# A change to a kernel

A Trainium2 kernel in raw Bass. Each change is traced through the code before it is run; then its result is given, and at the end why.

## The inputs

From the reference program:

~~~python
D_MODEL = 2048
BATCH = 1
SEQ = 512
DEPTH = 1
DEC_BATCH = 1
DEC_SEQ = 32
PAST_LEN = 128
CHUNK = 64
Q_BLOCK = 128
EPS = 1e-6
NEG_INF = -1e30
N_MOD = 6
MLA_HEADS = 8
QK_NOPE = 128
QK_ROPE = 64
V_HEAD = 128
KV_LORA = 512
ROPE_THETA = 10000.0
FOX_HEADS = 8
FOX_HEAD_DIM = 128
FORGET_BIAS_INIT = 2.0
PEER_HEADS = 8
N_KEYS = 128
N_EXPERTS = N_KEYS * N_KEYS
PEER_QDIM = 256
PEER_TOPK = 16
PEER_BLOCK = 128
MLA_Q_COLS = MLA_HEADS * (QK_NOPE + QK_ROPE)
FOX_COLS = FOX_HEADS * FOX_HEAD_DIM
SPLIT_0 = MLA_Q_COLS
SPLIT_1 = SPLIT_0 + KV_LORA
SPLIT_2 = SPLIT_1 + QK_ROPE
SPLIT_3 = SPLIT_2 + 3 * FOX_COLS
SPLIT_4 = SPLIT_3 + FOX_HEADS
SPLIT_5 = SPLIT_4 + D_MODEL
IN_COLS = SPLIT_5 + D_MODEL
kernel_name = "mla_fox_peer_streaming_encoder_step"
_drawn_inputs = setup_inputs
def setup_inputs(seed: int = 0) -> dict:
    key = jax.random.key(seed)
    ks = jax.random.split(key, 32)
    nrm = lambda k, shape, sc: jax.random.normal(k, shape, jnp.float32) * sc
    d = D_MODEL
    return {
        'x_prompt': nrm(ks[0], (BATCH, SEQ, d), 1.0),
        'x_sample': nrm(ks[1], (DEC_BATCH, DEC_SEQ, d), 1.0),
        'c_prompt': nrm(ks[2], (BATCH, d), 1.0),
        'c_sample': nrm(ks[3], (DEC_BATCH, d), 1.0),
        'cache_mla_latent': nrm(ks[4], (DEPTH, DEC_BATCH, PAST_LEN, KV_LORA), 1.0),
        'cache_mla_krope': nrm(ks[5], (DEPTH, DEC_BATCH, PAST_LEN, QK_ROPE), 1.0),
        'cache_fox_k': nrm(ks[6], (DEPTH, DEC_BATCH, PAST_LEN, FOX_HEADS, FOX_HEAD_DIM), 1.0),
        'cache_fox_v': nrm(ks[7], (DEPTH, DEC_BATCH, PAST_LEN, FOX_HEADS, FOX_HEAD_DIM), 1.0),
        'cache_fox_logf': jax.nn.log_sigmoid(nrm(ks[8], (DEPTH, DEC_BATCH, PAST_LEN, FOX_HEADS), 1.0) + FORGET_BIAS_INIT),
        'w_ada': nrm(ks[9], (DEPTH, d, N_MOD * d), 0.5 * d ** -0.5),
        'b_ada': nrm(ks[10], (DEPTH, N_MOD * d), 0.02),
        'norm1_g': 1.0 + nrm(ks[11], (DEPTH, d), 0.02),
        'w_in': nrm(ks[12], (DEPTH, d, IN_COLS), d ** -0.5),
        'fox_fbias': FORGET_BIAS_INIT + nrm(ks[13], (DEPTH, FOX_HEADS), 0.5),
        'kv_norm_g': 1.0 + nrm(ks[14], (DEPTH, KV_LORA), 0.02),
        'w_ukv': nrm(ks[15], (DEPTH, KV_LORA, MLA_HEADS * (QK_NOPE + V_HEAD)), KV_LORA ** -0.5),
        'w_o_mla': nrm(ks[16], (DEPTH, MLA_HEADS * V_HEAD, d), (MLA_HEADS * V_HEAD) ** -0.5),
        'w_o_fox': nrm(ks[17], (DEPTH, FOX_COLS, d), FOX_COLS ** -0.5),
        'w_out': nrm(ks[18], (DEPTH, d, d), d ** -0.5),
        'norm2_g': 1.0 + nrm(ks[19], (DEPTH, d), 0.02),
        'peer_wq': nrm(ks[20], (DEPTH, d, PEER_HEADS * PEER_QDIM), d ** -0.5),
        'peer_keys1': nrm(ks[21], (DEPTH, N_KEYS, PEER_QDIM // 2), (PEER_QDIM // 2) ** -0.5),
        'peer_keys2': nrm(ks[22], (DEPTH, N_KEYS, PEER_QDIM // 2), (PEER_QDIM // 2) ** -0.5),
        'peer_u': nrm(ks[23], (DEPTH, N_EXPERTS, d), d ** -0.5),
        'peer_v': nrm(ks[24], (DEPTH, N_EXPERTS, d), 1.0),
        'final_g': 1.0 + nrm(ks[25], (d,), 0.02),
    }
def setup_inputs(seed=0):
    import zlib
    import numpy as np
    out = dict(_drawn_inputs(seed))
    spreads = {}
    factors = {'cache_mla_krope': 2.912,
     'cache_fox_logf': 20.399,
     'norm1_g': 2.987,
     'kv_norm_g': 2.995,
     'final_g': 7.396,
     'norm2_g': 2.872}
    for name, (base, spread) in spreads.items():
        noise = np.random.default_rng([zlib.crc32(name.encode()), seed]).standard_normal(out[name].shape)
        drawn = base * np.exp(spread * noise) if base else spread * noise
        out[name] = __import__('jax').numpy.asarray(drawn.astype(out[name].dtype))
    for name, factor in factors.items():
        out[name] = (out[name] * factor).astype(out[name].dtype)
    return out
~~~

## The kernel

This version passes the check below. Parts that the changes do not touch are left out, as marked.

~~~python
import numpy as np
import concourse.bass as bass
from concourse import mybir
from contextlib import ExitStack
D, TP, TS, PAST = 2048, 512, 32, 128
T = TP + TS
P = 128
KC = D // P
NH, HD, ROPE, LORA = 8, 128, 64, 512
NKEY = T + PAST
QT = TP // P
NT = QT + 1
WG = (2 * P, 2 * P + TS)
CG = (0, 2 * P, T)
KHALF = NKEY // 2
CHUNK = 64
EPS = 1e-6
NEG = -1e30
SC_MLA = float(HD + ROPE) ** -0.5
SC_FOX = float(HD) ** -0.5
PH, NK, TOPK = 8, 128, 16
SLOTS = PH * TOPK
RING = 4
FB = 8
GR = 4
HB = 6
N_MOD = 6 * KC
ADA_A = 2 * KC
CKV, KRF, FOXV, MLAV = 4, 1, 8, 2
B_CKV = ADA_A
B_KRF = B_CKV + CKV
B_MLAV = B_KRF + KRF
B_MLA = B_MLAV + MLAV
B_FOXV = B_MLA + 4 * NH
B_FOX = B_FOXV + FOXV
B_MERGE = B_FOX + 4 * NH
B_OUT = B_MERGE + 4 * KC
B_WQ = B_OUT + 2 * KC
B_UT = B_WQ + KC
DN = 2
TD = DN * P
NB = B_UT + NK * NK // P
GT = ((0, 1), (2, 3, 4))
KT = ((0, 1), (0, 1, 2, 3, 4, 5))
SEQ, AT, UNIT = list(range(ADA_A)), {}, {}
def place(g, kind, j, b):
    AT[g, kind, j] = len(SEQ)
    SEQ.append(b)
def unit(*key):
    UNIT[key] = len(UNIT)
# ... lines 51 to 100 left out
S_UT = len(SEQ)
MG = KC * WG[1] + 4 * WG[1]
SC_AT = (((2, 0), (2, 128)), ((2, 0), (3, 0), (4, 0)))
SC_W = ((128, 256), (384, 512, TS + PAST))
PR_AT = ((0, 128), (0, 384, 896))
PR_W = 384 + 512 + TS + PAST
def head(g, i, fox=False):
    return 2 * NH * g + (NH if fox else 0) + i
def turns(a):
    return a if a < 2 * NH else 2 * a - 2 * NH
def rows(t):
    return P if t < QT else TS
def const_layout():
    names = [("ident", P), ("stack", P), ("band", TP), ("mask_mla", P), ("mask_fox", P), ("iota", TOPK),
             ("cos", T), ("sin", T), ("ones", P), ("token", NT)]
    at, out = 0, {}
    for n, w in names:
        out[n] = (at, w)
        at += w
    return out, at
def build(nc, wstream, x_t, c_t, c_rows, b_ada, g1, g2, kvg, final_g, fbias, lat_cache, kr_cache, kf_cache, vf_cache,
          logf_cache, keys, peer_u, peer_v, aug_ones, consts, outs):
    F32, U32 = mybir.dt.float32, mybir.dt.uint32
    ACT, ALU, AX = mybir.ActivationFunctionType, mybir.AluOpType, mybir.AxisListType
    (y_p, y_s, lat_p, kr_p, kf_p, vf_p, lf_p, lat_s, kr_s, kf_s, vf_s, lf_s) = outs
    clay, cw = const_layout()
    aug_q_dram = nc.dram_tensor("aug_q", (NH, 2, T), F32).ap()
    kT_dram = nc.dram_tensor("kT_dram", (NH, P, WG[0]), F32).ap()
    x2_dram = nc.dram_tensor("x2_dram", (2, P, D), F32).ap()
    dots_dram = nc.dram_tensor("dots_dram", (NK * NK, TD), F32).ap()
    aug_k_dram = nc.dram_tensor("aug_k", (NH, 2, NKEY), F32).ap()
    with ExitStack() as ctx:
        def sb(name, shape, dt=F32):
            return ctx.enter_context(nc.sbuf_tensor(name, shape, dt))
        def sem(name):
            return ctx.enter_context(nc.semaphore(name))
        ring = sb("ring", [P, RING, D])
        first = sb("first", [P, GR * D])
        hg = [first[:, 0:2 * D].rearrange("p (k t) -> p k t", k=KC), sb("h_last", [P, KC, WG[1]])]
        og = [first[:, 2 * D:4 * D].rearrange("p (k t) -> p k t", k=KC), sb("o_last", [P, KC, WG[1]])]
        offs = {}
        at = 0
# ... lines 143 to 148 left out
        def area(name, w, p=P, off=0):
            return arena[0:p, offs[name] + off:offs[name] + off + w]
# ... lines 151 to 157 left out
        rope_x = area("misc", WG[1], ROPE, WG[1])
        rope_r = area("misc", WG[1], ROPE, 2 * WG[1])
        aug_q = [area("misc", WG[1], 2), area("latT", WG[1], 2, NH * PAST)]
        aug_k = [area("misc", NKEY, 2, WG[1]), area("latT", NKEY, 2, NH * PAST + WG[1])]
        prob = area("prob", PR_W)
        probT = area("probT", 512 + 448)
        ktok = area("ktok", 3 * HD).rearrange("p (t d) -> p t d", t=3)
        kA = area("kA", 2 * WG[0]).rearrange("p (b t) -> p b t", b=2)
        fT = area("prob", WG[1], NH)
        F_W = WG[1] + PAST
        frow = area("probT", 2 * F_W, NH).rearrange("p (r t) -> p r t", r=2)
        merged = [arena[:, 0:KC * w].rearrange("p (k t) -> p k t", k=KC) for w in WG]
        sg = arena[:, KC * WG[1]:MG].rearrange("p (n t) -> p n t", n=4)
        late = sb("late", [P, 3 * D])
        crow = late[:, 0:2 * D].rearrange("p (g n) -> p g n", g=2)
        h2_acc = [late[:, t * D:(t + 1) * D] for t in range(2)]
        g2b = late[:, 2 * D:3 * D]
        fgb = sb("fgb", [P, D])
        sq_junk = arena[:, 2 * D:3 * D]
        h2_s = arena[:, 0:D]
        acc_s = arena[:, D:2 * D]
        h_last, o_last = (x.rearrange("p k t -> p (k t)") for x in (hg[1], og[1]))
        x2_tok = {2: h_last[:, 0:D], 3: h_last[:, D:2 * D], QT: o_last[:, 0:D]}
        g2b_s = o_last[:, D:2 * D]
        slots = [first[:, r * D:(r + 1) * D] for r in range(GR)] + [ring[:, r, :] for r in range(RING)]
        NC = TOPK * TOPK
        class Routing:
            def __init__(self, nt, width):
                at = [0]
                def route(w, pat, dt=None, **kw):
                    x = arena[:, at[0]:at[0] + w]
                    at[0] += w
                    assert at[0] <= offs["latT"]
                    return (x if dt is None else x.bitcast(dt)).rearrange(pat, **kw)
                nl = 2 * nt
                self.q = route(2 * width, "p (b t) -> p b t", b=2)
                self.s_head = route(HB * nl * NK, "p (b t s n) -> p b t s n", b=HB, t=nt, s=2)
                self.s_rest = route(nl * NK, "p (t s n) -> p t s n", t=nt, s=2)
                self.cand = route(nt * NC, "p (t n) -> p t n", t=nt)
                self.top_v = route(nl * TOPK, "p (t s k) -> p t s k", t=nt, s=2)
                self.top_i = route(nl * TOPK, "p (t s k) -> p t s k", U32, t=nt, s=2)
                self.top_if = route(nl * TOPK, "p (t s k) -> p t s k", t=nt, s=2)
                self.sel_f = route(2 * nt * TOPK, "p (s t k) -> p s t k", s=2, t=nt)
                self.sc_v = route(nt * TOPK, "p (t k) -> p t k", t=nt)
                self.ex_f = route(nt * TOPK, "p (t k) -> p t k", t=nt)
                self.sel = route(nt * TOPK, "p (t k) -> p t k", U32, t=nt)
                self.sel_a = route(nt * TOPK, "p (t k) -> p t k", U32, t=nt)
                self.sel_b = route(nt * TOPK, "p (t k) -> p t k", U32, t=nt)
                self.cand_rest = self.s_rest.rearrange("p t s n -> p t (s n)")
                self.hots = [x.rearrange("p t (k j) -> p t k j", k=TOPK) for x in (self.cand, self.cand_rest)]
# ... lines 208 to 212 left out
        kvgb = sb("kvgb", [P, LORA])
        keyT = sb("keyT", [P, 2, NK])
        cT = sb("cT", [P, KC, 2])
        bad = sb("bad", [P, N_MOD])
# ... lines 217 to 225 left out
        mrow = sb("mrow", [2, 4, P])
        got = sb("got", [P, 2, GR])
        stage = sb("stage", [P, 2, TD])
        prod = stage.rearrange("p a b -> p (a b)")[:, 0:512]
        part = sb("part", [P, 2, 4])
        msum = sb("msum", [P, 2, 2])
        SL = NT * SLOTS
        experts = sb("experts", [P, SL], U32)
        gates = sb("gates", [P, SL])
        at_dot = sb("at_dot", [P, DN * SLOTS], U32)
        wts = sb("wts", [P, QT * SLOTS + TS])
        gsum = sb("gsum", [P, NT * PH])
        quads = [ctx.enter_context(nc.psum_tensor(f"pq{i}", [P, D], F32)) for i in range(2)]
        pb = [quads[i // 4][:, (i % 4) * 512:(i % 4 + 1) * 512] for i in range(8)]
        w_in = [sem(f"w_in{r}") for r in range(RING)]
        w_used = [sem(f"w_used{r}") for r in range(RING)]
        small_in = sem("small_in")
        c_in, cst_in, bada_in = sem("c_in"), sem("cst_in"), sem("bada_in")
# ... lines 244 to 250 left out
        silu_ok = sem("silu_ok")
        ada_ok, row_ok, col_ps, col_ok = sem("ada_ok"), sem("row_ok"), sem("col_ps"), sem("col_ok")
        cf_ok, hn_ok, h_ok = sem("cf_ok"), sem("hn_ok"), sem("h_ok")
        tokm, v_ok, v_in = sem("tokm"), sem("v_ok"), sem("v_in")
        lat_ss, lat_rs, lat_rt, lat_ok = sem("lat_ss"), sem("lat_rs"), sem("lat_rt"), sem("lat_ok")
        latT_ps, latT_ok = sem("latT_ps"), sem("latT_ok")
        lat_out = sem("lat_out")
        v_out = sem("v_out")
        f_in, f_ps, f_z, f_l, logf_ok, cum_ps, frow_ok, aug_st = (sem("f_in"), sem("f_ps"), sem("f_z"), sem("f_l"), sem("logf_ok"),
                                                            sem("cum_ps"), sem("frow_ok"), sem("aug_st"))
        proj = sem("proj")
        proj_free = [sem(f"proj_free{b}") for b in range(2)]
        rope_in, rope_ok = sem("rope_in"), sem("rope_ok")
        krt_ps, krt_ok = sem("krt_ps"), sem("krt_ok")
        s_ok, mx_ok, exp_ok, prob_ok = sem("s_ok"), sem("mx_ok"), sem("exp_ok"), sem("prob_ok")
        pt_ps, pt_ok, pv_ok, o_ok = sem("pt_ps"), sem("pt_ok"), sem("pv_ok"), sem("o_ok")
        kA_st, kA_in = sem("kA_st"), [sem(f"kA_in{b}") for b in range(2)]
        aug_in = [sem(f"aug_in{b}") for b in range(2)]
        kt_ps, kt_ok, kt_out = sem("kt_ps"), sem("kt_ok"), sem("kt_out")
        mg_ps, sig_ok = sem("mg_ps"), sem("sig_ok")
        mg_free = [sem(f"mg_free{b}") for b in range(2)]
        q_ok, sc_ps, sc_ok = sem("q_ok"), sem("sc_ps"), sem("sc_ok")
        rt_used = sem("rt_used")
        smx_in, smx_ok, route_ok = sem("smx_in"), sem("smx_ok"), sem("route_ok")
        g_in = [sem(f"g_in{r}") for r in range(FB)]
        g_used = [sem(f"g_used{r}") for r in range(FB)]
        a_ps = sem("a_ps")
        a_free = [sem(f"a_free{j}") for j in range(2)]
        a_st = [sem(f"a_st{j}") for j in range(2)]
        ss_in = [sem(f"ss_in{j}") for j in range(2)]
        ss_free = [sem(f"ss_free{j}") for j in range(2)]
        s_clear = sem("s_clear")
        tok_ps, tok_ok, x2_out = sem("tok_ps"), sem("tok_ok"), sem("x2_out")
        dot_ok, gelu_ok = sem("dot_ok"), sem("gelu_ok")
        acc_ok, sum_ps, tail_ok = sem("acc_ok"), sem("sum_ps"), sem("tail_ok")
        y_pre, y_ss, y_rs, y_ok, y_rs2 = sem("y_pre"), sem("y_ss"), sem("y_rs"), sem("y_ok"), sem("y_rs2")
        y_out = sem("y_out")
        block = ctx.enter_context(nc.Block())
        NSMALL = 7
        A_PARTS = ((0, ADA_A // 4 - 2), (ADA_A // 4 - 2, ADA_A // 4))
        def later(i):
            return not isinstance(i, int) or i > 0
        def unit_done(key):
            return UNIT[key] + 1
        def unit_bank(key):
            return UNIT[key] % 2
        def unit_free(key):
            return UNIT[key] // 2
        NU = len(UNIT)
        QS, TRIPS = TS * SLOTS // P, NK // 4
        S_COL = QT * SLOTS
        T_H2S, T_FIN0, T_GELU_S = 8, 13, 22
        ORDER = ([("u", 0, c) for c in range(SLOTS)] + [("u", 1, c) for c in range(SLOTS)]
                 + [("v", 0, c) for c in range(SLOTS)] + [("x", 0, 0)]
                 + [("v", 1, c) for c in range(SLOTS // 2)] + [("u", QT, c) for c in range(QS)]
                 + [("v", 1, c) for c in range(SLOTS // 2, SLOTS)] + [("x", 1, 0)]
                 + [("v", QT, c) for c in range(QS)]
                 + [("v", t, c) for t in (2, 3) for c in range(SLOTS)])
        DENSE_END = 540
        TAIL = len(ORDER) - DN * SLOTS
        uses = [0] * (GR + RING)
        ENTRY = []
        for n, (kind, t, c) in enumerate(ORDER):
            slot = n % GR if n < DENSE_END else (n - DENSE_END) % (GR + RING)
            ENTRY.append((kind, t, c, slot, uses[slot]))
            uses[slot] += 1
        ACC = {2: 0, 3: 1}
        @block.sync
        def _(sp):
            for n, b in enumerate(SEQ):
                sp.wait_ge(w_used[n % RING], n // RING + 1)
                sp.dma_start(ring[:, n % RING, :], wstream[b]).then_inc(w_in[n % RING], 16)
            with sp.Fori(0, TRIPS) as i:
                for j in range(4):
                    n = S_UT + j
                    sp.wait_ge(w_used[n % RING], i + (n // RING + 1))
                    sp.dma_start(ring[:, n % RING, :], wstream[i * 4 + (B_UT + j)]).then_inc(w_in[n % RING], 16)
        @block.tensor
        def _(pe):
            def mm(out, lhsT, rhs, start=True, stop=True):
                return nc.tensor.matmul(out, lhsT, rhs, start=start, stop=stop)
            def tr(out, in_):
                p = in_.shape[0]
                return nc.tensor.transpose(out, in_, ident[0:p, 0:p])
            def blk(base, j, i=0, per=4):
                b = base + j
                pe.wait_ge(w_in[b % RING], 16 * (b // RING + 1) + 16 * (per // RING) * i)
                return b % RING
            def used(ins, slot):
                ins.then_inc(w_used[slot], 1)
            def ada_row(base, j, i, ps):
                s = blk(base, j, i)
                for k in range(KC):
                    last = mm(ps, cT[:, k, :], ring[:, s, k * P:(k + 1) * P], k == 0, k == KC - 1)
                last.then_inc(ada_ok, 1)
                pe.drain().then_inc(w_used[s], 1)
            def ada_cols(n, blocks, batch, ps):
                pe.wait_ge(row_ok, blocks)
                pe.wait_ge(col_ok, batch)
                for j in range(n):
                    last = mm(ps[:, 2 * j:2 * j + 2], mrow[:, j, :], ident[0:2, 0:2])
                last.then_inc(col_ps, 1)
            def sumsq():
                for hf in range(2):
                    mm(pb[hf][:, 0:WG[hf]], cn["ones"], rstd[:, CG[hf]:CG[hf + 1]]).then_inc(ssq_ok, 1)
# ... lines 356 to 365 left out
            def block_at(key):
                n = AT[key]
                pe.wait_ge(w_in[n % RING], 16 * (n // RING + 1))
                return n % RING
            def bank_for(key):
                pe.wait_ge(proj_free[unit_bank(key)], unit_free(key))
                return pb[unit_bank(key)]
            def project(key, s, off, m, src):
                ps = bank_for(key)
                for k in range(src.shape[1]):
                    last = mm(ps[0:m, 0:src.shape[2]], ring[:, s, off + k * m:off + (k + 1) * m], src[:, k, :],
                              k == 0, k == src.shape[1] - 1)
                last.then_inc(proj, 1)
            def evicted(key):
                pe.wait_ge(proj_free[unit_bank(key)], unit_free(key) + 1)
            def token_major(g, kind, c0):
                for c in range(4):
                    s = block_at((g, kind, c0 + c))
                    for kk in range(4):
# ... lines 385 to 387 left out
                        for i, t in enumerate(GT[g]):
                            m = rows(t)
                            last = mm(pb[2 + i][0:m, :], hg[g][:, k, i * P:i * P + m], ring[:, s, kk * 512:(kk + 1) * 512],
                                      k == 0, k == KC - 1)
                    used(last, s)
                pe.drain().then_inc(tokm, 1)
            def mla_values(g, n):
                s = block_at((g, "mlav", n))
                for t in KT[g]:
                    a, m = (t * P, rows(t)) if t < 5 else (T, P)
                    ps = bank_for((g, "v", n, t))
                    for k in range(4):
                        last = mm(ps[0:m, :], latT[:, k, a:a + m], ring[:, s, k * 512:(k + 1) * 512], k == 0, k == 3)
                    last.then_inc(proj, 1)
                pe.drain().then_inc(w_used[s], 1)
# ... lines 403 to 440 left out
            def proj_mla(g, i):
                s = block_at((g, "q", i))
                project((g, "q", i), s, 0, P, hg[g])
                pe.drain().then_inc(w_used[s], 1)
                s = block_at((g, "rkn", i))
                project((g, "r", i), s, 0, ROPE, hg[g])
                for c, keys_of in enumerate([latT[:, :, 0:WG[0]]] if g == 0 else [latT[:, :, 0:KHALF], latT[:, :, KHALF:NKEY]]):
                    project((g, "kn", i, c), s, KC * ROPE, P, keys_of)
                pe.drain().then_inc(w_used[s], 1)
            def score_place(g, i):
                t = GT[g][i]
                b, c = SC_AT[g][i]
                return rows(t), slice(i * P, i * P + rows(t)), pb[b][0:rows(t), c:c + SC_W[g][i]]
            def scores_mla(g, h):
                pe.wait_ge(rope_ok, 9 * g + h + 2)
                evicted((g, "r", h))
                evicted((g, "kn", h, 0))
                evicted((g, "kn", h, g))
                for i, t in enumerate(GT[g]):
                    m, q, ps = score_place(g, i)
                    ks = slice(0, SC_W[g][i]) if t < QT else slice(TP, NKEY)
                    mm(ps, qn[:, q], kn[:, ks], True, False)
                    last = mm(ps, qr[:, q], krT[:, ks], False, True)
                last.then_inc(s_ok, 1)
            def scores_fox(g, h):
# ... lines 466 to 475 left out
                for i, t in enumerate(GT[g]):
                    m, q, ps = score_place(g, i)
                    own = CG[g]
                    if t == QT:
                        parts = [(0, TS, kn[:, 2 * P:2 * P + TS], TP), (TS, TS + PAST, kf_past[:, h, :], T)]
                    else:
# ... lines 482 to 492 left out
                def pt(bank, col, i, kt, m=P, w=P):
                    return tr(pb[bank][0:w, col:col + m], prob[0:m, PR_AT[g][i] + kt:PR_AT[g][i] + kt + w])
# ... lines 495 to 520 left out
            def proj_fox(g, i):
                for kind in ("fq", "fk"):
                    s = block_at((g, kind, i))
                    project((g, kind, i), s, 0, P, hg[g])
                    pe.drain().then_inc(w_used[s], 1)
            def keys_out(g, h):
                for i, t in enumerate(GT[g]):
                    m = rows(t)
                    last = tr(pb[6][0:m, i * P:(i + 1) * P], kn[:, i * P:i * P + m])
                last.then_inc(kt_ps, 1)
            def mixers(g):
# ... lines 532 to 565 left out
                pe.wait_ge(o_ok, 2 * NH * (g + 1) + 1)
            def chain(out, slot, off, src, k0, n):
                for k in range(n):
                    last = mm(out, ring[:, slot, off + k * P:off + (k + 1) * P], src[:, k0 + k, :], k == 0, k == n - 1)
                return last
            def merge(g, j):
# ... lines 572 to 584 left out
            def unit(g, kind, j, src):
                s = block_at((g, kind, j))
                ps = bank_for((g, kind, j))
                for k in range(KC):
                    if kind == "wq" and j == 0:
                        pe.wait_ge(h_ok, KC * (g + 1) + k + 1)
                    last = mm(ps[:, 0:WG[g]], ring[:, s, k * P:(k + 1) * P], src[:, k, :], k == 0, k == KC - 1)
                last.then_inc(proj, 1)
                pe.drain().then_inc(w_used[s], 1)
            def scores(g, n):
                at = KC * g + n
                pe.wait_ge(q_ok, at + 1)
                pe.wait_ge(sc_ok, at - 1 + 1)
                for i, t in enumerate(GT[g]):
                    m = rows(t)
                    last = mm(pb[2 + n % 2][0:m, i * P:(i + 1) * P], routing[g].q[:, n % 2, i * P:i * P + m], keyT[:, n % 2, :])
                last.then_inc(sc_ps, 1)
            def gate2_rows(g):
                for k in range(KC):
                    c = 4 + k // 4
                    last = mm(pb[c][:, (k % 4) * P:(k % 4 + 1) * P],
                              mod[:, 5 * KC + k, g:g + 1].to_broadcast([P, P]), ident)
                last.then_inc(tok_ps, 1)
            def tokens_of(src, c0, m):
                for k in range(KC):
                    last = tr(pb[4 + k // 4][0:m, (k % 4) * P:(k % 4 + 1) * P], src[:, k, c0:c0 + m])
                last.then_inc(tok_ps, 1)
# ... lines 612 to 632 left out
            def staged(n, work, *args):
                def go():
                    pe.wait_ge(tok_ok, n)
                    work(*args)
                return go
# ... lines 638 to 644 left out
            def dense(t0, t1):
                with pe.Fori(t0, t1) as i:
                    for j in range(4):
                        n = S_UT + j
                        s = n % RING
                        pe.wait_ge(w_in[s], 16 * i + 16 * (n // RING + 1))
                        pe.wait_ge(a_free[j % 2], 2 * i + j // 2 + 1)
                        for k in range(KC):
                            last = mm(pb[j % 2][:, 0:TD], ring[:, s, k * P:(k + 1) * P], hg[1][:, k, 0:TD], k == 0, k == KC - 1)
                        last.then_inc(a_ps, 1)
                        pe.drain().then_inc(w_used[s], 1)
            for n in (KC - 2, KC - 1):
# ... lines 657 to 674 left out
        def _(act):
            def a(out, in_, fn=ACT.Copy, **kw):
                return nc.scalar.activation(out, in_, fn, **kw)
# ... lines 678 to 682 left out
            def root(n, c0, c1):
                act.wait_ge(var_ok, n + 1)
                a(rstd[:, c0:c1], rstd[:, c0:c1], ACT.Sqrt).then_inc(rstd_ok, 1)
            AFFINE = (((0, slice(0, WG[0]), 0),), ((1, slice(0, 2 * P), 0), (1, slice(2 * P, WG[1]), 1)))
            def norm(n, scale0, parts, coef):
                with act.Fori(0, KC) as k:
                    act.wait_ge(hn_ok, n * KC + k + 1)
                    act.wait_ge(cf_ok, coef)
                    for g, cols, c in parts:
                        last = a(hg[g][:, k, cols], hg[g][:, k, cols], ACT.Identity, scale=cf[:, k, c:c + 1],
                                 bias=mod[:, scale0 + k, c:c + 1])
                    last.then_inc(h_ok, 1)
            def copy_rows(n, blocks, batch, src):
                act.wait_ge(col_ps, batch)
                for j in range(n):
                    act.wait_ge(ada_ok, blocks - n + j + 1 if len(src) > 1 else blocks)
                    a(mrow[:, j, :], src[j] if len(src) > 1 else src[0][:, j * P:(j + 1) * P]).then_inc(row_ok, 1)
            def rows_trip(i):
                copy_rows(4, 4 * i + 4, i + 1, [pb[2 + j][0:2, 0:P] for j in range(4)])
# ... lines 702 to 721 left out
            def keep_unit(key, dst, m, w, **kw):
                act.wait_ge(proj, unit_done(key))
                a(dst, pb[unit_bank(key)][0:m, 0:w], **kw).then_inc(proj_free[unit_bank(key)], 1)
            def keep_rope(key, n, w):
                act.wait_ge(proj, unit_done(key))
                if n > 0:
                    act.wait_ge(rope_ok, n)
                ps = pb[unit_bank(key)]
                a(rope_x[:, 0:w], ps[0:ROPE, 0:w])
                a(rope_r[0:32, 0:w], ps[32:64, 0:w])
                a(rope_r[32:64, 0:w], ps[0:32, 0:w])
                return ps
            def mla_values(g, n):
                for t in KT[g]:
                    m = rows(t) if t < 5 else P
                    keep_unit((g, "v", n, t), v_half[0:m, t, :], m, 512)
            def split_out(dst_p, dst_s, src, g, done, pat, **kw):
                t0 = GT[g][0]
                act.dma_start(dst_p.rearrange(pat, p=P, **kw)[:, t0:t0 + 2], src[:, 0:2]).then_inc(done, 16)
                if g == 1:
                    act.dma_start(dst_s, src[0:TS, 2]).then_inc(done, 16)
# ... lines 743 to 788 left out
            def softmax_exp(g, n, scale):
                act.wait_ge(mx_ok, n + 1)
                for i, t in enumerate(GT[g]):
                    m, (b, c), at, w = rows(t), SC_AT[g][i], PR_AT[g][i], SC_W[g][i]
                    a(prob[0:m, at:at + w], pb[b][0:m, c:c + w], ACT.Exp,
                      bias=stat[0:m, 2, t:t + 1], scale=scale, accum_out=stat[0:m, 3, t:t + 1])
                act.drain().then_inc(exp_ok, 1)
# ... lines 796 to 808 left out
            def copy_o(g, n):
                act.wait_ge(pv_ok, n + 2)
                a(og[g][:, n - head(g, 0), :], pb[7][:, 0:WG[g]])
                act.drain().then_inc(o_ok, 1)
            def evict_mla(g, i):
                w = WG[g]
                act.wait_ge(s_ok, head(g, i))
                keep_unit((g, "q", i), qn[:, 0:w], P, w)
                keep_rope((g, "r", i), 9 * g + 1 + i, w)
                act.drain().then_inc(proj_free[unit_bank((g, "r", i))], 1)
                act.drain().then_inc(rope_in, 1)
                for c in range(g + 1):
                    kw_ = KHALF if g else WG[0]
                    keep_unit((g, "kn", i, c), kn[:, c * kw_:(c + 1) * kw_], P, kw_)
            def fox_values(g, n):
# ... lines 824 to 837 left out
                if g == 1:
                    act.dma_start(vf_s[0, 0].rearrange("s h d -> s (h d)")[:, cols], v_half[0:TS, QT, :]).then_inc(v_out, 16)
            def load_aug(g, i):
                b = i % 2 if g else 0
                act.dma_start(aug_q[b][:, 0:WG[g]], aug_q_dram[i, :, CG[g]:CG[g + 1]]).then_inc(aug_in[b], 16)
                kw_ = NKEY if g else WG[0]
                act.dma_start(aug_k[b][:, 0:kw_], aug_k_dram[i, :, 0:kw_]).then_inc(aug_in[b], 16)
            def load_keys(i):
                act.dma_start(kA[:, i % 2, :], kT_dram[i]).then_inc(kA_in[i % 2], 16)
# ... lines 847 to 862 left out
            def copy_keys(g, i):
                act.wait_ge(kt_ps, NH * g + i + 1)
                act.wait_ge(kt_out, 16 * i if g == 0 else 16 * NH + 32 * i)
                act.wait_ge(kr_out, 16 + 32 * g)
                a(ktok[:, 0:2, :], pb[6][:, 0:2 * P].rearrange("p (t d) -> p t d", t=2))
                if g == 1:
                    a(ktok[0:TS, 2, :], pb[6][0:TS, 2 * P:3 * P])
                act.drain().then_inc(kt_ok, 1)
                act.wait_ge(kt_ok, NH * g + i + 1)
                split_out(kf_p[0, 0, :, i, :], kf_s[0, 0, :, i, :], ktok, g, kt_out, "(t p) d -> p t d")
# ... lines 873 to 907 left out
            def to_sbuf(dst, m=P, at=(0,)):
                for g in at:
                    for c in range(4):
                        a(dst[g:g + m, c * 512:(c + 1) * 512], pb[4 + c][0:m, :])
                return act.drain().then_inc(tok_ok, 1)
# ... lines 913 to 928 left out
                def keep(n):
                    at = KC * g + n
                    h = n // 2
                    act.wait_ge(sc_ps, at + 1)
                    if h >= HB:
                        act.wait_ge(rt_used, PH * g + h - HB + 1)
                    dst, ps = r.s_head[:, h % HB, :, n % 2, :], pb[2 + n % 2]
                    a(dst[:, 0:2, :], ps[:, 0:2 * P].rearrange("p (t k) -> p t k", t=2))
                    if nt == 3:
                        a(dst[0:TS, 2, :], ps[0:TS, 2 * P:3 * P])
                    act.drain().then_inc(sc_ok, 1)
# ... lines 940 to 949 left out
            def gelu(n, c0, w):
                act.wait_ge(dot_ok, n + 1)
                a(wts[:, c0:c0 + w], wts[:, c0:c0 + w], ACT.Gelu).then_inc(gelu_ok, 1)
            def keep_x2(t):
                act.wait_ge(tok_ps, t + 1)
                to_sbuf(h2_acc[t])
                act.wait_ge(tok_ok, t + 1)
                act.dma_start(x2_dram[t], h2_acc[t]).then_inc(x2_out, 16)
            def keep_g2():
                act.wait_ge(tok_ps, 3)
                to_sbuf(g2b)
            def keep_h2(t):
                act.wait_ge(tok_ps, t + 4)
                act.wait_ge(x2_out, 32)
                to_sbuf(h2_acc[t])
# ... lines 965 to 979 left out
            queries(1, {})
            def dense_out(i, first=False):
                for j in range(4):
                    act.wait_ge(a_ps, 4 * i + j + 1)
                    if not first or j >= 2:
                        act.wait_ge(a_st[j % 2], 32 * i + 16 * (j // 2))
                    a(stage[:, j % 2, :], pb[j % 2][:, 0:TD]).then_inc(a_free[j % 2], 1)
                    act.wait_ge(a_free[j % 2], 2 * i + j // 2 + 2)
                    act.dma_start(dots_dram[bass.ds(P * (4 * i + j), P), :], stage[:, j % 2, :]).then_inc(a_st[j % 2], 16)
            gelu(1, SLOTS, SLOTS)
            dense_out(0, True)
# ... lines 991 to 1001 left out
            def dots_in(i):
                for lap in range(2):
                    act.wait_ge(ss_in[lap], 16 * GR * (i + 1))
                    c = 2 * SLOTS + FB * i + GR * lap
                    a(wts[:, c:c + GR], got[:, lap, :]).then_inc(ss_free[lap], 1)
                act.drain()
                w = wts[:, 2 * SLOTS + FB * i:2 * SLOTS + FB * (i + 1)]
                a(w, w, ACT.Gelu).then_inc(tail_ok, 1)
            def finish(n, t, y):
                m = rows(t)
                act.wait_ge(y_pre, n + 1)
                a(sq_junk[0:m, :], y[0:m, :], ACT.Square, accum_out=stat[0:m, 0, t:t + 1])
                act.drain().then_inc(y_ss, 1)
                act.wait_ge(y_rs, n + 1)
                a(stat[0:m, 1, t:t + 1], stat[0:m, 1, t:t + 1], ACT.Sqrt).then_inc(y_rs2, 1)
            def store(n, t, y):
                act.wait_ge(y_ok, n + 1)
                dst = y_p[0, t * P:(t + 1) * P, :] if t < QT else y_s[0, :, :]
                act.dma_start(dst, y[0:rows(t), :]).then_inc(y_out, 16)
# ... lines 1021 to 1027 left out
            with act.Fori(T_GELU_S, TRIPS) as i:
                dense_out(i)
            for n, t in enumerate((2, 3, QT)):
                act.wait_ge(tok_ps, 7 + n)
                to_sbuf(x2_tok[t], rows(t))
            act.wait_ge(tok_ps, 10)
            to_sbuf(g2b_s)
            finish(1, 1, h2_acc[1])
            dots_in(0)
            dots_in(1)
            store(1, 1, h2_acc[1])
            for i in range(2, 8):
                dots_in(i)
            finish(2, QT, x2_tok[QT])
            store(2, QT, x2_tok[QT])
            for i in range(8, 18):
                dots_in(i)
# ... lines 1045 to 1052 left out
        def _(dve):
            v = nc.vector
            def mod_out(n, batch, idx, ps):
                dve.wait_ge(col_ps, batch + 2)
                v.tensor_tensor(mod[:, bass.ds(idx, n), :], ps.rearrange("p (n g) -> p n g", g=2),
                                bad[:, bass.ds(idx, n)].rearrange("p (n o) -> p n o", o=1).to_broadcast([P, n, 2]),
                                ALU.add).then_inc(col_ok, 1)
            def mod_block(idx):
                n = AT[0, "mod", idx]
                sl = n % RING
                dve.wait_ge(w_in[sl], 16 * (n // RING + 1))
                for c in range(4):
                    cc = slice(c * 512, (c + 1) * 512)
                    v.tensor_tensor_reduce(out=prod, in0=ring[:, sl, cc], in1=crow[:, 0, cc], scale=1.0, scalar=0.0,
                                           op0=ALU.mult, op1=ALU.add, accum_out=part[:, 0, c:c + 1])
                    dve.drain()
                v.tensor_tensor_reduce(out=ring[:, sl, :], in0=ring[:, sl, :], in1=crow[:, 1, :], scale=1.0, scalar=0.0,
                                       op0=ALU.mult, op1=ALU.add, accum_out=msum[:, 0, 1:2]).then_inc(w_used[sl], 1)
                v.reduce_sum(msum[:, 0, 0:1], part[:, 0, :], AX.X)
# ... lines 1072 to 1074 left out
            def norm(n, parts):
                for q, (ps, c0, c1) in enumerate(parts):
                    dve.wait_ge(ssq_ok, n + q + 1)
                    v.tensor_scalar(rstd[:, c0:c1], ps[:, 0:c1 - c0], 1.0 / D, EPS, ALU.mult, ALU.add)
                dve.drain()
                c0, c1 = parts[0][1], parts[-1][2]
                v.reciprocal(rstd[:, c0:c1], rstd[:, c0:c1])
                dve.drain().then_inc(var_ok, 1)
            def scaled(n, groups):
                dve.wait_ge(rstd_ok, n + 1)
                with dve.Fori(0, KC) as k:
                    for g in groups:
                        last = v.tensor_tensor(hg[g][:, bass.ds(k, 1), :].rearrange("p o t -> p (o t)"),
                                               og[g][:, bass.ds(k, 1), :].rearrange("p o t -> p (o t)"),
                                               rstd[:, CG[g]:CG[g + 1]], ALU.mult)
                    last.then_inc(hn_ok, 1)
            def coefs(g, scale0):
                v.tensor_scalar(cf[:, :, :], mod[:, scale0:scale0 + KC, :], 1.0, None, ALU.add)
                dve.drain()
                v.tensor_tensor(cf[:, :, :], cf[:, :, :], g[:, :].rearrange("p (k o) -> p k o", o=1).to_broadcast([P, KC, 2]), ALU.mult)
                dve.drain().then_inc(cf_ok, 1)
# ... lines 1096 to 1098 left out
            def squares(k):
                dve.wait_ge(x_in[k], 32)
                for g in range(2):
                    xs = og[g][:, 4 * k:4 * k + 4, :]
                    v.tensor_tensor(hg[g][:, 4 * k:4 * k + 4, :], xs, xs, ALU.mult)
# ... lines 1104 to 1124 left out
            def rotate(dst, g, n):
                dve.wait_ge(rope_in, n)
                cols, w = slice(CG[g], CG[g + 1]), WG[g]
                v.tensor_tensor(rope_x[:, 0:w], rope_x[:, 0:w], cn["cos"][0:ROPE, cols], ALU.mult)
                v.tensor_tensor(rope_r[:, 0:w], rope_r[:, 0:w], cn["sin"][0:ROPE, cols], ALU.mult)
                dve.drain()
                v.tensor_tensor(dst, rope_x[:, 0:w], rope_r[:, 0:w], ALU.add)
                dve.drain().then_inc(rope_ok, 1)
# ... lines 1133 to 1175 left out
            def row_max(g, n, mask, scale):
                ts = slice(GT[g][0], GT[g][0] + len(GT[g]))
                dve.wait_ge(s_ok, n + 1)
                for i, t in enumerate(GT[g]):
                    b, c = SC_AT[g][i]
                    if t < QT:
                        d = pb[b][:, c + t * P:c + (t + 1) * P]
                        v.tensor_tensor(d, d, mask, ALU.add)
# ... lines 1184 to 1193 left out
            def divide(g, n):
                ts = slice(GT[g][0], GT[g][0] + len(GT[g]))
                dve.wait_ge(exp_ok, n + 1)
                v.reciprocal(stat[:, 3, ts], stat[:, 3, ts])
                dve.drain()
                for i, t in enumerate(GT[g]):
                    m, at = rows(t), PR_AT[g][i]
                    pr = prob[0:m, at:at + SC_W[g][i]]
                    v.tensor_scalar(pr, pr, stat[0:m, 3, t:t + 1], None, ALU.mult)
                dve.drain().then_inc(prob_ok, 1)
# ... lines 1204 to 1229 left out
            def merge(g, j):
                q, w, at = j % 2, WG[g], KC * g + j
                if g == 0:
                    mod_block(4 * KC + j)
                dve.wait_ge(sig_ok, at + 1)
                s0, s1 = sg[:, 2 * q, 0:w], sg[:, 2 * q + 1, 0:w]
                v.tensor_tensor(s0, s0, pb[4 * q + 2][:, 0:w], ALU.mult)
                v.tensor_tensor(s1, s1, pb[4 * q + 3][:, 0:w], ALU.mult)
                dve.drain()
                v.tensor_tensor(merged[g][:, j, :], s0, s1, ALU.add)
                dve.drain().then_inc(mg_free[q], 1)
# ... lines 1241 to 1254 left out
            def second_norm(g):
                dve.drain().then_inc(sq_ok, 1)
                norm(2 + g, [(pb[4], CG[g], CG[g + 1])])
                if g == 0:
                    coefs(g2T, 4 * KC)
                scaled(1 + g, (g,))
# ... lines 1261 to 1275 left out
            def route(g, fill):
# ... lines 1277 to 1279 left out
                def part_of(x, h):
                    return x[:, t0 * SLOTS:(t0 + nt) * SLOTS].rearrange("p (t h k) -> p t h k", t=nt, h=PH)[:, :, h, :]
                for h in range(PH):
# ... lines 1283 to 1312 left out
                    dve.drain()
                    v.scalar_tensor_tensor(r.ex_f, r.sel_f[:, 0], float(NK), r.sel_f[:, 1], ALU.mult, ALU.add)
                    dve.drain()
                    v.tensor_copy(part_of(experts, h), r.ex_f)
# ... lines 1317 to 1344 left out
            def weights(n, c0, w):
                dve.wait_ge(gelu_ok, n + 1)
                v.tensor_tensor(wts[:, c0:c0 + w], wts[:, c0:c0 + w], gates[:, c0:c0 + w], ALU.mult)
                dve.drain()
            def arrived(n):
                kind, t, c, slot, use = ENTRY[n]
                dve.wait_ge(g_in[slot], 16 * (use + 1))
                return slots[slot], slot
            def dot_product(n, h2):
                row, slot = arrived(n)
                col = ENTRY[n][1] * SLOTS + ENTRY[n][2]
                v.tensor_tensor_reduce(out=row, in0=row, in1=h2, scale=1.0, scalar=0.0,
                                       op0=ALU.mult, op1=ALU.add, accum_out=wts[:, col:col + 1]).then_inc(g_used[slot], 1)
            def add_row(n, acc):
                row, slot = arrived(n)
                col = ENTRY[n][1] * SLOTS + ENTRY[n][2]
                w = wts[:, col:col + 1]
                if ENTRY[n][2] == 0:
                    v.tensor_scalar(acc, row, w, None, ALU.mult)
                else:
                    v.scalar_tensor_tensor(acc, row, w, acc, ALU.mult, ALU.add)
                dve.drain().then_inc(g_used[slot], 1)
            def finish_var(n, t):
                m = rows(t)
                dve.wait_ge(y_ss, n + 1)
                st = stat[0:m, 1, t:t + 1]
                v.tensor_scalar(st, stat[0:m, 0, t:t + 1], 1.0 / D, EPS, ALU.mult, ALU.add)
                dve.drain()
                v.reciprocal(st, st)
                dve.drain().then_inc(y_rs, 1)
            def finish_scale(n, t, y):
                m = rows(t)
                dve.wait_ge(fg_in, 16)
                dve.wait_ge(y_rs2, n + 1)
                v.scalar_tensor_tensor(y[0:m, :], y[0:m, :], stat[0:m, 1, t:t + 1], fgb[0:m, :], ALU.mult, ALU.mult).then_inc(y_ok, 1)
            def residual(n, t):
                row, slot = arrived(n)
                y = h2_acc[t]
                v.tensor_tensor(y, y, g2b, ALU.mult)
                dve.drain()
                v.tensor_tensor(y, y, row, ALU.add).then_inc(g_used[slot], 1)
                dve.drain().then_inc(y_pre, 1)
            def shallow():
                n = 0
                for t in range(2):
                    for c in range(SLOTS):
                        dot_product(n, h2_acc[t])
                        n += 1
                        if c == SLOTS - 1:
                            dve.drain().then_inc(dot_ok, 1)
                        yield n
                for t in range(2):
                    weights(t, t * SLOTS, SLOTS)
                    for c in range(SLOTS):
                        if t == 1 and c == SLOTS // 2:
                            dve.wait_ge(tok_ok, 6)
                            for q in range(QS):
# ... lines 1402 to 1405 left out
                                yield n
                        add_row(n, h2_acc[t])
                        n += 1
                        yield n
# ... lines 1410 to 1420 left out
            def take(n):
                for _ in range(n):
                    next(peer)
            def rest(after):
                for n in peer:
                    for step in after.get(n, ()):
                        step()
            def nothing(n):
                pass
# ... lines 1430 to 1452 left out
            x0 = 3 * SLOTS + 1
            rest({x0 + 56: [lambda: finish_var(0, 0)], x0 + 60: [lambda: finish_scale(0, 0, h2_acc[0])],
                  TAIL - 8: [lambda: finish_var(1, 1)]})
            def tail(i):
                dve.wait_ge(tail_ok, i + 1)
                c = 2 * SLOTS + FB * i
                w = wts[:, c:c + FB]
                v.tensor_tensor(w, w, gates[:, c:c + FB], ALU.mult)
                dve.drain()
                for e in range(FB):
                    add_row(TAIL + FB * i + e, quads[ACC[2 + i // 16]][:, :])
            def last_sum(t):
                y = x2_tok[t]
                acc = quads[ACC[t]][:, :]
                v.tensor_tensor(acc, acc, g2b, ALU.mult)
                dve.drain()
                v.tensor_tensor(y, y, acc, ALU.add)
                dve.drain().then_inc(y_pre, 1)
            def sample_sum():
                y, tmp = x2_tok[QT][0:TS, :], quads[1][0:TS, :]
                dve.wait_ge(sum_ps, 1)
                dve.wait_ge(tok_ok, 10)
                v.tensor_tensor(tmp, tmp, g2b_s[0:TS, :], ALU.mult)
                dve.drain()
                v.tensor_tensor(y, y, tmp, ALU.add)
                dve.drain().then_inc(y_pre, 1)
            after = {0: [lambda: finish_scale(1, 1, h2_acc[1])], 3: [sample_sum], 5: [lambda: finish_var(2, QT)],
                     7: [lambda: finish_scale(2, QT, x2_tok[QT])], 15: [lambda: last_sum(2)],
                     16: [lambda: finish_var(3, 2)], 17: [lambda: finish_scale(3, 2, x2_tok[2])]}
            for i in range(2 * SLOTS // FB):
                tail(i)
                for step in after.get(i, ()):
                    step()
            last_sum(3)
            finish_var(4, 3)
            finish_scale(4, 3, x2_tok[3])
        @block.gpsimd
        def _(pool):
            g = nc.gpsimd
            for s in w_used + mg_free + g_used + a_free + ss_free + [sc_ok, col_ps, col_ok, o_ok, pv_ok]:
                pool.sem_inc(s, 1)
            def gather_row(n):
                kind, t, c, slot, use = ENTRY[n]
                pool.wait_ge(g_used[slot], use + 1)
                if kind == "x":
                    pool.dma_start(slots[slot], x2_dram[t]).then_inc(g_in[slot], 16)
                else:
                    col = t * SLOTS + c
                    g.indirect_dma_start(out=slots[slot], out_offset=None, in_=peer_u if kind == "u" else peer_v,
                                         in_offset=bass.IndirectOffsetOnAxis(ap=experts[:, col:col + 1], axis=0)).then_inc(g_in[slot], 16)
            def gather_dot(c):
                lap, r = c // GR % 2, c % GR
                if r == 0:
                    pool.wait_ge(ss_free[lap], c // FB + 1)
                g.indirect_dma_start(out=got[:, lap, r:r + 1], out_offset=None, in_=dots_dram.rearrange("e (t o) -> (e t) o", o=1),
                                     in_offset=bass.IndirectOffsetOnAxis(ap=at_dot[:, c:c + 1], axis=0)).then_inc(ss_in[lap], 16)
            pool.wait_ge(route_ok, 1)
            pool.wait_ge(proj, unit_done((0, "wq", KC - 1)))
            pool.wait_ge(tok_ps, 5)
            for n in range(TAIL):
                if ENTRY[n][1] == QT and ENTRY[n][2] == 0:
                    pool.wait_ge(route_ok, 2)
                if n == DENSE_END + GR:
                    pool.wait_ge(a_ps, NK)
                gather_row(n)
            for j in range(2):
                pool.wait_ge(a_st[j], 16 * NK // 2)
            for c in range(FB):
                gather_dot(c)
            for c in range(DN * SLOTS):
                gather_row(TAIL + c)
                if c + FB < DN * SLOTS:
                    gather_dot(c + FB)
            pool.wait_ge(lat_out, 48)
            pool.wait_ge(kr_out, 48)
def kernel(**inp):
    import concourse.bacc as bacc
    from concourse.bass_utils import run_bass_kernel_spmd
    x = {k: np.ascontiguousarray(v) for k, v in inp.items()}
    def feat(a):
        return np.ascontiguousarray(a.T.reshape(-1, P, a.shape[0]).transpose(1, 0, 2))
    def cols(v):
        return np.ascontiguousarray(v.reshape(-1, P).T)
    def block(w):
        return w.reshape(-1, P, w.shape[1]).transpose(1, 0, 2).reshape(P, -1)
    def pad(*parts):
        b = np.zeros((P, D), np.float32)
        at = 0
        for p_ in parts:
            b[:, at:at + p_.shape[1]] = p_
            at += p_.shape[1]
        return b
# ... lines 1545 to 1552 left out
    def ada(n):
        return block(w_ada[:, n * P:(n + 1) * P])
    def ada_t(n):
        return w_ada[:, n * P:(n + 1) * P].T
    stream = np.empty((NB, P, D), np.float32)
    n = [0]
    def put(b):
        stream[n[0]] = b
        n[0] += 1
# ... lines 1562 to 1594 left out
    for j in range(KC):
        put(block(x["peer_wq"][0][:, j * P:(j + 1) * P]))
    for j in range(NK * NK // P):
        put(block(x["peer_u"][0][j * P:(j + 1) * P].T))
    assert n[0] == NB
    lay, cw = const_layout()
    cst = np.zeros((P, cw), np.float32)
    def const(name, a):
        cst[:a.shape[0], lay[name][0]:lay[name][0] + a.shape[1]] = a
# ... lines 1604 to 1644 left out
    args = {k: nc.dram_tensor(k, a.shape, f32, kind="ExternalInput").ap() for k, a in arrays.items()}
    outs = [nc.dram_tensor(f"out{j}", s, f32, kind="ExternalOutput").ap() for j, s in enumerate(shapes)]
# ... lines 1647 to 1650 left out
~~~

## The check

Each version is built for the chip and then run in the instruction-level simulator with its race detector on. The run must end, and the outputs must be finite and agree with the reference within bounds. A version can fail by a data race, a semaphore race, a deadlock, NaN or inf, wrong values, a read of memory that it has not written, or a refusal by the build. The simulator fills memory that was never written with NaN and refuses most reads of bytes that still belong to an earlier tile.

## Change 1, to the kernel above

~~~diff
--- before.py
+++ after.py
@@ -1516,7 +1516,7 @@
                     pool.wait_ge(a_ps, NK)
                 gather_row(n)
             for j in range(2):
-                pool.wait_ge(a_st[j], 16 * NK // 2)
+                pool.wait_ge(a_st[j], 16 * (NK // 2 - 8))
             for c in range(FB):
                 gather_dot(c)
             for c in range(DN * SLOTS):
~~~

### Trace

1. One hunk, in the gpsimd stream after the `for n in range(TAIL)` loop. `pool.wait_ge(a_st[j], 16 * NK // 2)` becomes `16 * (NK // 2 - 8)`. With NK = 128 the threshold on `a_st[0]` and `a_st[1]` falls from 1024 to 896. The buffer behind it is `dots_dram` (16384 rows of TD = 256 floats), read next by `gather_dot`. No shape, tile or bank changes.

2. Writers of `dots_dram`: `dense_out(i)` on the Activation queue issues `act.dma_start(dots_dram[bass.ds(P * (4 * i + j), P), :], stage[:, j % 2, :]).then_inc(a_st[j % 2], 16)`. TRIPS = 32 and four j per trip give 128 stores, 64 per semaphore.
 - Trip 0: j=0 writes rows 0..127 (`a_st[0]` to 16), and j=2 rows 256..383 (to 32).
 - Trip 16: j=1 writes rows 8320..8447 (`a_st[1]` to 528).
 - Trip 31: j=2 writes rows 16128..16255 (`a_st[0]` to 1024), and j=3 rows 16256..16383 (`a_st[1]` to 1024).
 
 The old value therefore meant every store had landed. The new one means 56 per semaphore, so blocks 112..127 are not covered by this wait alone.

3. Readers: `gather_dot(c)` indirectly reads `dots_dram` viewed as `(e t) o` at offsets `at_dot[:, c:c + 1]`. The lines that fill `at_dot` are not printed, but the offsets come from routed experts, which may be any of 16384. Rows 14336..16383 cannot be excluded from the first gather.

4. Does an earlier Pool wait close the gap? The loop has `if n == DENSE_END + GR: pool.wait_ge(a_ps, NK)`. ORDER has 128+128+128+1+64+32+64+1+32+256 = 834 entries, so TAIL = 834 - 256 = 578. The trigger is n = 544, below 578, so the wait runs. `a_ps` at 128 means the last dense matmul finished.

5. What does that imply for stores? Before block 127 the PE waits `a_free[1]` >= 2*31+1+1 = 64; one comes from Pool's initial `sem_inc`, so 63 copies of bank 1 are done. Copy 63 (i=31, j=1) waited `a_st[1]` >= 32*31 = 992, that is 62 stores. Bank 0 gives the same through j=2. So on reaching the edited line both semaphores already hold at least 992, and 896 is passed at once. The gap narrows from sixteen blocks to blocks 124..127.

6. Can later waits in ACT narrow it more? For j >= 2 on trip 31, `act.wait_ge(a_st[j % 2], 32 * i + 16 * (j // 2))` asks 1008, so store 63 of each bank lands before store 64 is issued. Any signal ACT sends after its dense loop therefore covers blocks 124 and 125. Stores 64 (blocks 126 and 127) have no later wait in `dense_out`, since there is no trip 32.

7. Could the remaining row gathers, n = 544..577, order stores 64? Each waits on `g_used[slot]`, raised by consumers of rows. The consumers of `("v", QT, c)` are partly in omitted lines and might follow a `tok_ok` from ACT after the dense loop. Such a chain would prove the stores were issued. For the Activation queue the Trainium skill's DMA page says a DMA that reads what an earlier one wrote must wait on the first's completion semaphore; issue order or a shared engine is no substitute. An ACT drain likewise does not wait for the store's semaphore.

8. Does a printed line elsewhere see 1024? The DVE and ACT tail wait on `ss_in`, `tail_ok`, `tok_ps`, `tok_ok`, `sum_ps`, `g_in`, `fg_in` and `y_*`; none is a completion of `a_st`. The ACT end and some PE lines are left out, so nothing is claimed of them. The Pool stream around the gathers is fully printed, and its only completion wait on these stores was the edited line.

9. Deadlock: a lower threshold is met earlier, so no stall is added. Semaphore race: each bank's store k+1 is issued only after store k's 16 arrived, so 896 names exactly 56 full stores, and nothing clears `a_st`. This closes.

10. Values: the final stores take around 2 µs, and up to 34 row gathers lie between the `a_ps` wait and the first dot gather. Stale or never-written bytes are thus unlikely in practice, and finite correct output is plausible. The missing order remains on every schedule.

11. Weighing: the certain fault is the unordered pair of stores 64 on `a_st[0]` and `a_st[1]` against `gather_dot` reads of `dots_dram`. An unwritten read or wrong value needs unfavourable timing. The forecast is a data race report on `dots_dram`; the main doubt is whether an omitted line carries the completion or the slack hides the pair.

Verdict before the run: it fails with a data race (chance of passing: 20 in 100).

### Result

The version failed with a data race.

~~~text
RaceCondition: Single-core race (core 0)
READ(dots_dram) without proper synchronization with prior op WRITE(dots_dram) that updates a_st0 to 1024, but this READ only waited on a_st0 >= 992. Both are SDMA packets (numbered per (queue, engine) ring, over the whole run, in the order their producers registered them): prior is packets on HWDGE queue of Activation (qActDynamicHW) engines 0,1,2,3,4,5,6,7,8,9,10,11,12,13,14,15 (#252 on engine 0); current is packet #578 on SWDGE queue 0 (qPoolDynamic) engine 4: different DMA queues, and nothing but a waited semaphore orders packets across queues. Remedy: wait the earlier DMA's semaphore befor [cut]
Prior Instruction I-9313 : ACT DMACopy out=[dt.float32@dots_dram_set:R[Activation_tmp_9311][[256, 128], [1, 256]], R64[Activation_bcreg1_lo:Activation_bcreg1_hi]] in=[dt.float32@stage_set:[[512, 128], [1, 256]], R64[Activation_bcreg1_lo:Activation_bcreg1_hi]] queue=qActDynamicHW mode=Copy oob_is_err=True cce_op=AluOpType.bypass single_packet=False ant_dge_precooked=True  update:S[a_st0]+=16
Current Instruction I-17612 :  PL DMACopy out=[dt.float32@got_set:[[8, 128], [1, 1]]] in=[dt.float32@dots_dram_set:[[1, 4194304], [1, 1]], dt.uint32@at_dot_set:[[256, 128], [1, 1]], R[Pool_last_index_17610]] queue=qPoolDynamic mode=Copy oob_is_err=True cce_op=AluOpType.bypass single_packet=False ant_dge_precooked=False  update:S[ss_in0]+=16
~~~

## Why change 1 failed

Another version passed the same check. Against the failing version:

~~~diff
--- before.py
+++ after.py
@@ -179,7 +179,7 @@
         h_last, o_last = (x.rearrange("p k t -> p (k t)") for x in (hg[1], og[1]))
         x2_tok = {2: h_last[:, 0:D], 3: h_last[:, D:2 * D], QT: o_last[:, 0:D]}
         g2b_s = o_last[:, D:2 * D]
-        slots = [first[:, r * D:(r + 1) * D] for r in range(GR)] + [ring[:, r, :] for r in range(RING)]
+        slots = [first[:, r * D:(r + 1) * D] for r in range(GR)]
         NC = TOPK * TOPK
         class Routing:
             def __init__(self, nt, width):
@@ -272,8 +272,8 @@
         q_ok, sc_ps, sc_ok = sem("q_ok"), sem("sc_ps"), sem("sc_ok")
         rt_used = sem("rt_used")
         smx_in, smx_ok, route_ok = sem("smx_in"), sem("smx_ok"), sem("route_ok")
-        g_in = [sem(f"g_in{r}") for r in range(FB)]
-        g_used = [sem(f"g_used{r}") for r in range(FB)]
+        g_in = [sem(f"g_in{r}") for r in range(GR)]
+        g_used = [sem(f"g_used{r}") for r in range(GR)]
         a_ps = sem("a_ps")
         a_free = [sem(f"a_free{j}") for j in range(2)]
         a_st = [sem(f"a_st{j}") for j in range(2)]
@@ -306,12 +306,11 @@
                  + [("v", 1, c) for c in range(SLOTS // 2, SLOTS)] + [("x", 1, 0)]
                  + [("v", QT, c) for c in range(QS)]
                  + [("v", t, c) for t in (2, 3) for c in range(SLOTS)])
-        DENSE_END = 540
         TAIL = len(ORDER) - DN * SLOTS
-        uses = [0] * (GR + RING)
+        uses = [0] * GR
         ENTRY = []
         for n, (kind, t, c) in enumerate(ORDER):
-            slot = n % GR if n < DENSE_END else (n - DENSE_END) % (GR + RING)
+            slot = n % GR
             ENTRY.append((kind, t, c, slot, uses[slot]))
             uses[slot] += 1
         ACC = {2: 0, 3: 1}
@@ -1476,7 +1475,7 @@
                 dve.drain()
                 v.tensor_tensor(y, y, tmp, ALU.add)
                 dve.drain().then_inc(y_pre, 1)
-            after = {0: [lambda: finish_scale(1, 1, h2_acc[1])], 3: [sample_sum], 5: [lambda: finish_var(2, QT)],
+            after = {0: [lambda: finish_scale(1, 1, h2_acc[1])], 3: [sample_sum], 6: [lambda: finish_var(2, QT)],
                      7: [lambda: finish_scale(2, QT, x2_tok[QT])], 15: [lambda: last_sum(2)],
                      16: [lambda: finish_var(3, 2)], 17: [lambda: finish_scale(3, 2, x2_tok[2])]}
             for i in range(2 * SLOTS // FB):
@@ -1512,11 +1511,9 @@
             for n in range(TAIL):
                 if ENTRY[n][1] == QT and ENTRY[n][2] == 0:
                     pool.wait_ge(route_ok, 2)
-                if n == DENSE_END + GR:
-                    pool.wait_ge(a_ps, NK)
                 gather_row(n)
             for j in range(2):
-                pool.wait_ge(a_st[j], 16 * (NK // 2 - 8))
+                pool.wait_ge(a_st[j], 16 * NK // 2)
             for c in range(FB):
                 gather_dot(c)
             for c in range(DN * SLOTS):
~~~

The edited line `pool.wait_ge(a_st[j], 16 * (NK // 2 - 8))` asks for 896, but the 64 stores on each `a_st[j]` end at 1024. Pool's earlier `pool.wait_ge(a_ps, NK)` already proves more than 896. The last matmul on each bank needs `a_free` at 64, that is one initial increment and 63 copies. Copy 63 followed a wait for `a_st` >= 32 * 31 = 992. This matches the message's "only waited on a_st0 >= 992".

The prior WRITE takes `a_st0` to 1024. That is trip 31, j = 2, rows 16128..16255 of `dots_dram`. The READ, I-17612, is a `gather_dot` that updates `ss_in0`, likely the first one. It can pick any row and runs on the Pool queue, while the store runs on the Activation queue.

The deciding rule comes from the message and the DMA page: only a waited completion semaphore orders DMAs on different queues.

In the repair, `16 * NK // 2` restores 1024 and cures the order. The removed `a_ps` wait guarded gathers into ring slots, which that version no longer uses. In the passing kernel the same 1024 wait protected these lines.

A chip could be harmed too: an indirect gather could read rows not yet landed. How often is not run.

The trace in hindsight. The forecast was right. Steps 2, 5 and 8 decided it: 64 stores per semaphore end at 1024, the `a_ps` chain proves 62 stores (992), and no printed Pool wait other than the edited one covers the rest. The message repeats both 992 and 1024.

Recounted: 834 entries, TAIL 578, trigger at 544, 34 gathers left, 896 = 56 stores, row 14336 = block 112. 

Step 7 left open whether omitted consumer lines carried an order from Activation. The result settles that none raised this READ's known value of `a_st0` above 992. Step 3 assumed that the unseen `at_dot` values may name any row; the checker accepted that pair as overlapping. Step 10's remark on likely correct output is not run.

To carry over. When a wait on DMA completions before an indirect read is lowered, count all the stores that feed the buffer, then compute what the reader's other waits already prove. Any store beyond both is unordered, because a finished matmul or an issued DMA does not show that its store has landed.
